# A change to a kernel

A Trainium2 kernel in Tile for eight cores. Each change is traced through the code before it is run; then its result is given, and at the end why.

## The inputs

From the reference program:

~~~python
D_MODEL = 1024
BATCH = 1
SEQ = 1024
DEPTH = 1
CHUNK = 64
Q_BLOCK = 128
EPS = 1e-6
DIFF_HEADS = 8
DIFF_DH = 64
DIFF_W = DIFF_HEADS * 2 * DIFF_DH
CH_HEADS = 8
CH_DH = 64
CH_W = CH_HEADS * CH_DH
CH_LEFT = 8
REL_CLIP = 128
PEER_HEADS = 8
PEER_NKEYS = 128
PEER_NEXP = PEER_NKEYS * PEER_NKEYS
PEER_DKEY = 128
PEER_TOPK = 16
PEER_BLOCK = 128
IN_SIZES = (DIFF_W, DIFF_W, DIFF_W, CH_W, CH_W, CH_W, D_MODEL, D_MODEL)
IN_COLS = sum(IN_SIZES)
IN_SPLITS = tuple(int(s) for s in np.cumsum(IN_SIZES)[:-1])
kernel_name = "hybrid_diffattn_chunkattn_peer"
_drawn_inputs = setup_float32
def setup_float32(seed: int = 0) -> dict:
    key = jax.random.key(0)
    ks = jax.random.split(key, 20)
    n = jax.random.normal
    f32 = jnp.float32
    L, D = DEPTH, D_MODEL
    return {
        "x": n(ks[0], (BATCH, SEQ, D), f32),
        "norm1_w": 1.0 + 0.02 * n(ks[1], (L, D), f32),
        "w_in": n(ks[2], (L, D, IN_COLS), f32) * D ** -0.5,
        "b_gate": 0.01 * n(ks[3], (L, 2 * D), f32),
        "diff_lq1": 0.1 * n(ks[4], (L, DIFF_DH), f32),
        "diff_lk1": 0.1 * n(ks[5], (L, DIFF_DH), f32),
        "diff_lq2": 0.1 * n(ks[6], (L, DIFF_DH), f32),
        "diff_lk2": 0.1 * n(ks[7], (L, DIFF_DH), f32),
        "diff_subln_w": 1.0 + 0.02 * n(ks[8], (L, 2 * DIFF_DH), f32),
        "chunk_rel_bias": 0.1 * n(ks[9], (L, CH_HEADS, 2 * REL_CLIP + 1), f32),
        "w_branch_diff": n(ks[10], (L, DIFF_W, D), f32) * DIFF_W ** -0.5,
        "w_branch_chunk": n(ks[11], (L, CH_W, D), f32) * CH_W ** -0.5,
        "w_out": n(ks[12], (L, D, D), f32) * D ** -0.5,
        "norm2_w": 1.0 + 0.02 * n(ks[13], (L, D), f32),
        "peer_wq": n(ks[14], (L, D, PEER_HEADS * PEER_DKEY), f32) * D ** -0.5,
        "peer_keys": n(ks[15], (L, PEER_HEADS, 2, PEER_NKEYS, PEER_DKEY // 2), f32) * (PEER_DKEY // 2) ** -0.5,
        "peer_u": n(ks[16], (L, PEER_NEXP, D), f32) * D ** -0.5,
        "peer_v": n(ks[17], (L, PEER_NEXP, D), f32) * D ** -0.5,
        "final_norm_w": 1.0 + 0.02 * n(ks[18], (D,), f32),
    }
def setup_float32(seed=0):
    import zlib
    import numpy as np
    out = dict(_drawn_inputs(seed))
    spreads = {}
    factors = {'norm1_w': 3.607,
     'b_gate': 8.0,
     'diff_lk1': 4.352,
     'diff_lq2': 4.58,
     'diff_subln_w': 6.741,
     'chunk_rel_bias': 8.0,
     'norm2_w': 8.0,
     'peer_wq': 4.093,
     'peer_keys': 4.087,
     'peer_u': 4.519,
     'peer_v': 4.069,
     'final_norm_w': 2.907}
    for name, (base, spread) in spreads.items():
        noise = np.random.default_rng([zlib.crc32(name.encode()), seed]).standard_normal(out[name].shape)
        drawn = base * np.exp(spread * noise) if base else spread * noise
        out[name] = __import__('jax').numpy.asarray(drawn.astype(out[name].dtype))
    for name, factor in factors.items():
        out[name] = (out[name] * factor).astype(out[name].dtype)
    return out
def setup_inputs():
    return {k: jnp.asarray(v).astype(jnp.bfloat16) for k, v in setup_float32(0).items()}
~~~

## The kernel

This version passes the check below. Parts that the changes do not touch are left out, as marked.

~~~python
import numpy as np
import ml_dtypes
# ... lines 3 to 9 stand in the diff
GROUPS = [list(range(8))]
NEG = -1e30
EPS = 1e-6
LAM_INIT = 0.2
def input_shard_spec():
    return {}
def _tables():
    k = np.arange(1024)
    pos = np.zeros((8, 2, 1024), np.float32)
    cor = np.zeros((8, 128, 128), np.float32)
    q = np.arange(128)[:, None]
    kk = np.arange(128)[None, :]
    for h in range(8):
        sl = 2.0 ** -(h + 1)
        pos[h, 0] = sl * (k // 32 * 32)
        pos[h, 1] = sl * (k % 32)
        cor[h] = np.where(kk // 64 > q // 64, NEG, np.where(kk > q, -2.0 * sl * (kk - q), 0.0))
    m4 = np.where((q >= 64) & (kk < 64), NEG, 0.0)
# ... lines 28 to 143 stand in the diff
    nc = tc.nc
    pid = nc.partition_id()
    x, w_in = ins["x"][0], ins["w_in"][0]
    out = outs[0][0]
    pos_np, cor_np, msk_np = _tables()
    pos_d = nc.inline_tensor(pos_np, name="c_pos")
    cor_d = nc.inline_tensor(cor_np, name="c_cor")
    msk_d = nc.inline_tensor(msk_np, name="c_msk")
    tab = np.array([(a << 4) | b for a, b in PAIRS], np.int32)
    tab_d = nc.inline_tensor(np.ascontiguousarray(np.broadcast_to(tab, (128, 50))), name="c_tab")
    tn_d = nc.dram_tensor("toep", [128, 768], BF)
    LIMIT = 207 * 1024
    with tc.sbuf_pool(name="mem", bufs=1) as mem, tc.psum_pool(name="ps", bufs=1) as pp:
# ... lines 157 to 166 left out
        for nm, kb, ph in BIG:
            reserved[nm] = find(int(kb * 1024), ph)
        def T(shape, dtype, name, ph):
            size = int(np.prod(shape[1:])) * (2 if dtype in (BF, F16) else 4)
            size = (size + 31) // 32 * 32
            off = reserved[name] if name in reserved else find(size, ph)
            return mem.tile(list(shape), dtype, name=name, offset=off)
        rots = {}
        def R(shape, dtype, name, bufs, ph):
            if name not in rots:
                rots[name] = [0, [T(shape, dtype, f"{name}_{i}", ph) for i in range(bufs)]]
            rots[name][0] += 1
            return rots[name][1][rots[name][0] % bufs]
        def ps2(name="s2"):
            return pp.tile([128, 1024], F32, name=name, tag="s2", bufs=2)
        def ps1(shape=(128, 512), dtype=F32, name="t1"):
# ... lines 183 to 198 stand in the diff
        junk = T([128, 1024], BF, "junk", (0, 6))
        iof = T([128, 128], F32, "iof", (0, 0))
        nc.gpsimd.iota(iof[:], pattern=[[1, 128]], base=0, channel_multiplier=0, allow_small_or_imprecise_dtypes=True)
        iop = T([128, 1], F32, "iop", (0, 0))
        nc.gpsimd.iota(iop[:], pattern=[[1, 1]], base=0, channel_multiplier=1, allow_small_or_imprecise_dtypes=True)
        iot = T([128, 128], I32, "iot", (0, 3))
        nc.gpsimd.iota(iot[:], pattern=[[1, 128]], base=0, channel_multiplier=0)
        idb = T([128, 128], BF, "idb", (0, 6))
        nc.vector.tensor_scalar(out=idb[:], in0=iof[:], scalar1=iop[:], scalar2=None, op0=ALU.is_equal)
        idh = T([128, 128], F16, "idh", (0, 6))
        nc.vector.tensor_copy(out=idh[:], in_=idb[:])
        idf = T([128, 128], F32, "idf", (0, 6))
        nc.vector.tensor_copy(out=idf[:], in_=idb[:])
        onef = T([128, 128], F32, "onef", (0, 1.5))
# ... lines 213 to 221 stand in the diff
        n1r = T([8, 128], BF, "n1r", (0, 0))
        nc.sync.dma_start(out=n1r[:], in_=ins["norm1_w"][0].rearrange("(a p) -> a p", p=128))
        def load_w(j):
            c0, wd = [None, (1024, 128), (3072, 64), (3584, 64)][j]
# ... lines 226 to 280 stand in the diff
        tabi = T([128, 50], I32, "tabi", (0, 3))
        nc.sync.dma_start(out=tabi[:], in_=tab_d[:])
        Wg3 = wv3[:, :, 4608:6656]
        for i in range(4):
# ... lines 285 to 291 stand in the diff
            nc.vector.tensor_scalar(out=tmp, in0=ss, scalar1=1.0 / n, scalar2=EPS, op0=ALU.mult, op1=ALU.add)
            nc.gpsimd.tensor_tensor(out=dst, in0=tmp, in1=mhalf[:, 0:dst.shape[1]], op=ALU.pow)
        w1p = ps1([128, 8], BF, "w1p")
        nc.tensor.transpose(w1p[:], n1r[:], idb[0:8, 0:8])
        w1c = T([128, 8], F32, "w1c", (0, 2))
        nc.vector.tensor_copy(out=w1c[:], in_=w1p[:])
        ss = T([128, 9], F32, "ss", (0, 2))
        rs = T([128, 9], F32, "rs", (0, 2))
        rt = T([128, 9], F32, "rt", (0, 0))
        rsb = T([128, 1024], F32, "rsb", (0, 0.5))
# ... lines 302 to 312 stand in the diff
            rp = ps2("rp")[:, 0:512]
            for i in range(4):
                dg = R([128, 128], F32, "dg", 2, (0, 0))
                nc.vector.tensor_scalar(out=dg[:], in0=idf[:], scalar1=rs[:, hf * 4 + i:hf * 4 + i + 1], scalar2=None, op0=ALU.mult)
                nc.tensor.matmul(rp[:, i * 128:(i + 1) * 128], lhsT=onef[:], rhs=dg[:], start=True, stop=True)
            nc.scalar.copy(out=rsb[:, hf * 512:(hf + 1) * 512], in_=rp)
        L, H = slice(0, 64), slice(64, 128)
        def project(col, hf, ps):
            store_qk(col, hf, project_mm(col, hf, ps))
# ... lines 322 to 362 stand in the diff
                nc.tensor.matmul(pv[:], lhsT=xT[:, d, i * 128:(i + 1) * 128], rhs=Wv[:, d, :], start=d == 0, stop=d == 7)
# ... lines 364 to 379 stand in the diff
            square_x(i)
        nc.scalar.activation(out=junk[:], in_=xo[:], func=AF.Square, accum_out=ss[:, 8:9])
        spread_rs(1)
        rsqrt_mean(rs[:, 8:9], ss[:, 8:9], 1024.0, rt[:, 8:9])
        lp = T([128, 2, 64], F32, "lp", (0, 1))
        ld = T([128, 2], F32, "ld", (0, 1))
        lam = T([128, 1], F32, "lam", (0, 1))
        for i in range(2):
            nc.vector.tensor_tensor(out=lp[:, i, :], in0=lamv[:, 2 * i, :], in1=lamv[:, 2 * i + 1, :], op=ALU.mult)
        nc.vector.reduce_sum(out=ld[:], in_=lp[:], axis=AX.X)
        le = T([128, 2], F32, "le", (0, 1))
        nc.scalar.activation(out=le[:], in_=ld[:], func=AF.Exp)
        nc.vector.tensor_tensor(out=lam[:], in0=le[:, 1:2], in1=le[:, 0:1], op=ALU.subtract)
        nc.vector.tensor_scalar(out=lam[:], in0=lam[:], scalar1=-LAM_INIT, scalar2=None, op0=ALU.add)
        cc = relr[:, 256:257]
        nc.vector.tensor_tensor(out=BT[:, 4, :], in0=T0[:], in1=msk[:, 1, :], op=ALU.add)
        nc.vector.tensor_tensor(out=BT[:, 0, :], in0=msk[:, 0, :], in1=cc.broadcast_to([128, 128]), op=ALU.add)
        nc.vector.tensor_copy(out=BT[:, 1:3, :], in_=cc.unsqueeze(2).broadcast_to([128, 2, 128]))
        cp = ps1([128, 24], BF, "cp")
        nc.tensor.transpose(cp[:], colr[0:24, :], idb[0:24, 0:24])
        colc = T([128, 24], F32, "colc", (0, 2))
        nc.vector.tensor_scalar(out=colc[:, 0:16], in0=cp[:, 0:16], scalar1=0.5, scalar2=None, op0=ALU.mult)
        nc.vector.tensor_copy(out=colc[:, 16:24], in_=cp[:, 16:24])
        osd = T([128, 8, 128], F16, "osd", (0.4, 2))
        osc = T([128, 8, 64], F16, "osc", (0.4, 2))
        ofd = T([128, 8, 128], F32, "ofd", (0.4, 1))
# ... lines 406 to 411 left out
        def softmax_T(s, n, qb, j):
            nb = n // 128
            nc.vector.reduce_max(out=mx[:, qb, j:j + 1], in_=s[:, 0:n], axis=AX.X, negate=True)
            p = R([128, 1024], F16, "p", 2, (0.4, 1))
            nc.scalar.activation(out=p[:, 0:n], in_=s[:, 0:n], func=AF.Exp, bias=mx[:, qb, j:j + 1], accum_out=zz[:, qb, j:j + 1])
            nc.vector.reciprocal(out=zr[:, qb, j:j + 1], in_=zz[:, qb, j:j + 1])
            pt = ps1([128, 8, 128], F16, "pt")
            for b in range(nb):
                nc.tensor.transpose(pt[:, b, :], p[:, b * 128:(b + 1) * 128], idh[:])
            pT = R([128, 8, 128], F16, "pT", 2, (0.4, 1))
            if (qb + j) % 2 == 0:
                nc.scalar.copy(out=pT[:, 0:nb, :], in_=pt[:, 0:nb, :])
# ... lines 424 to 426 left out
        def attend(qb):
            qs = slice(qb * 128, (qb + 1) * 128)
            n = (qb + 1) * 128
            po = ps1([128, 320], F32, "po")
            for j in range(2):
                s = ps2()
# ... lines 433 to 440 stand in the diff
                for b in range(qb + 1):
                    nc.tensor.matmul(po[:, j * 128:(j + 1) * 128], lhsT=pT[:, b, :], rhs=Vt[:, b, 0:128], start=b == 0, stop=b == qb)
            b0 = max(0, qb - 4)
            nb = qb + 1 - b0
            n = nb * 128
# ... lines 446 to 453 stand in the diff
            for b in range(nb):
                nc.tensor.matmul(po[:, 256:320], lhsT=pT[:, b, :], rhs=Vt[:, b0 + b, 128:192], start=b == 0, stop=b == nb - 1)
            t1 = R([128, 128], F32, "t1", 2, (0.4, 1))
            nc.vector.tensor_scalar(out=t1[:], in0=po[:, 0:128], scalar1=zr[:, qb, 0:1], scalar2=None, op0=ALU.mult)
            t2 = R([128, 128], F32, "t2", 2, (0.4, 1))
            nc.vector.tensor_scalar(out=t2[:], in0=po[:, 128:256], scalar1=zr[:, qb, 1:2], scalar2=lam[:], op0=ALU.mult, op1=ALU.mult)
            nc.vector.tensor_tensor(out=ofd[:, qb, :], in0=t1[:], in1=t2[:], op=ALU.add)
            nc.scalar.activation(out=junk[:, 0:128], in_=ofd[:, qb, :], func=AF.Square, accum_out=oss[:, qb:qb + 1])
            rsqrt_mean(ors[:, qb:qb + 1], oss[:, qb:qb + 1], 128.0, ort[:, qb:qb + 1])
            nc.vector.tensor_scalar(out=osc[:, qb, :], in0=po[:, 256:320], scalar1=zr[:, qb, 2:3], scalar2=None, op0=ALU.mult)
            nc.vector.scalar_tensor_tensor(out=osd[:, qb, :], in0=ofd[:, qb, :], scalar=ors[:, qb:qb + 1], in1=subw8[:],
                                           op0=ALU.mult, op1=ALU.mult)
        subw8 = T([128, 128], F32, "subw8", (0, 1))
# ... lines 467 to 472 stand in the diff
            values(i, psf)
        for qb in range(4, 8):
            attend(qb)
        with tc.manual_schedule(engines={mybir.EngineType.PE}):
            ord_ = T([128, 8, 128], F16, "ord", (0.6, 2))
            orc = T([128, 8, 64], F16, "orc", (0.6, 2))
# ... lines 479 to 482 left out
            with tc.collective(replica_groups=GROUPS, shared_outs=[ord_[:], orc[:]], sems=2) as cl:
                i0 = cl.remote_dma_broadcast_einops(orc[:], osc[:], remote_sem=cl.sems[0], rearrange="R p S f -> S p R f")
                i1 = cl.remote_dma_broadcast_einops(ord_[:], osd[:], remote_sem=cl.sems[1], rearrange="R p S f -> S p R f")
                cl.wait_inc(cl.sems[0], i0, acquire=[orc[:]])
                cl.wait_inc(cl.sems[1], i1, acquire=[ord_[:]])
            wbd = T([128, 8, 1024], BF, "wbd", (0.6, 2))
            wbc = T([128, 4, 1024], BF, "wbc", (0.6, 2))
            wot = T([128, 8, 1024], BF, "wot", (0.6, 2))
            wq = T([128, 8, 1024], BF, "wq", (0.6, 3))
            nc.sync.dma_start(out=wbd[:], in_=ins["w_branch_diff"][0].rearrange("(a p) c -> p a c", p=128))
            nc.sync.dma_start(out=wbc[:], in_=ins["w_branch_chunk"][0].rearrange("(a p) c -> p a c", p=128))
            nc.sync.dma_start(out=wot[:], in_=ins["w_out"][0].rearrange("(a p) c -> p a c", p=128))
            nc.sync.dma_start(out=wq[:], in_=ins["peer_wq"][0].rearrange("(a p) c -> p a c", p=128))
            w1x = w1c[:].unsqueeze(2)
            rpo = psf([128, 128], F32, "rpo")
            dgo = T([128, 128], F32, "dgo", (0.6, 1.5))
            nc.gpsimd.tensor_scalar(out=dgo[:], in0=idf[:], scalar1=rs[:, 8:9], scalar2=None, op0=ALU.mult)
            nc.tensor.matmul(rpo[:], lhsT=onef[:], rhs=dgo[:], start=True, stop=True)
            xw = T([128, 8, 128], F32, "xw", (0.6, 1.5))
            nc.gpsimd.tensor_tensor(out=xw[:], in0=xoT[:], in1=w1x.broadcast_to([128, 8, 128]), op=ALU.mult)
            xgT = T([128, 8, 128], F16, "xgT", (0.6, 2))
            nc.vector.tensor_tensor(out=xgT[:], in0=xw[:], in1=rpo[:].unsqueeze(1).broadcast_to([128, 8, 128]), op=ALU.mult)
            gt = T([128, 16, 128], F16, "gt", (0.6, 2))
            def gate(c4):
                pg = (psf if c4 < 2 else ps1)([128, 4, 128], F32, "pg")
                for i in range(4):
                    c = c4 * 4 + i
                    for d in range(8):
                        nc.tensor.matmul(pg[:, i, :], lhsT=Wg[:, d, c * 128:(c + 1) * 128], rhs=xgT[:, d, :], start=d == 0, stop=d == 7)
                for i in range(4):
                    c = c4 * 4 + i
                    nc.scalar.activation(out=gt[:, c, :], in_=pg[:, i, :], func=AF.Tanh, scale=0.5, bias=colc[:, c:c + 1])
            KBD = T([128, 8, 256], BF, "KBD", (0.6, 3))
            nc.gpsimd.memset(KBD[:], 0.0)
# ... lines 517 to 519 left out
            nc.vector.tensor_copy(out=KBD[0:64, :, 0:128], in_=tk[0:64, :, :])
            nc.vector.tensor_copy(out=KBD[64:128, :, 128:256], in_=tk[64:128, :, :])
            for c4 in range(4):
                gate(c4)
            odT = T([128, 8, 128], F16, "odT", (2, 2))
            ocT = T([128, 4, 128], F16, "ocT", (2, 2))
            tp = ps1([128, 4, 128], F16, "tpc")
            for h in range(4):
                nc.tensor.transpose(tp[:, h, :], orc[:, 2 * h:2 * h + 2, :].rearrange("p a b -> p (a b)"), idh[:])
            nc.scalar.copy(out=ocT[:], in_=tp[:])
            tp = ps1([128, 8, 128], F16, "tpo")
            for h in range(8):
                nc.tensor.transpose(tp[:, h, :], ord_[:, h, :], idh[:])
            nc.vector.tensor_copy(out=odT[:], in_=tp[:])
            mgT = T([128, 8, 128], F16, "mgT", (2, 2))
            for c4 in range(2):
                pd = ps1([128, 4, 128], F32, "pd")
                for i in range(4):
                    cs = slice((c4 * 4 + i) * 128, (c4 * 4 + i + 1) * 128)
                    for h in range(8):
                        nc.tensor.matmul(pd[:, i, :], lhsT=wbd[:, h, cs], rhs=odT[:, h, :], start=h == 0, stop=h == 7)
                pc = ps1([128, 4, 128], F32, "pc")
                for i in range(4):
                    cs = slice((c4 * 4 + i) * 128, (c4 * 4 + i + 1) * 128)
                    for h in range(4):
                        nc.tensor.matmul(pc[:, i, :], lhsT=wbc[:, h, cs], rhs=ocT[:, h, :], start=h == 0, stop=h == 3)
                c8 = slice(c4 * 4, c4 * 4 + 4)
                m1 = R([128, 4, 128], F32, "m1", 2, (2, 2))
                m2 = R([128, 4, 128], F32, "m2", 2, (2, 2))
# ... lines 549 to 555 stand in the diff
            h1w = T([128, 8, 128], F32, "h1w", (2, 2))
            sq = T([128, 8, 128], BF, "sq", (2, 2))
            h1h = T([128, 8, 128], F16, "h1h", (2, 3))
            pss = ps1([128, 128], F32, "pss")
            pst = psf([128, 1], F32, "pst")
            for c4 in range(2):
                c8 = slice(c4 * 4, c4 * 4 + 4)
                pw = ps1([128, 4, 128], F32, "pw")
                for i in range(4):
                    cs = slice((c4 * 4 + i) * 128, (c4 * 4 + i + 1) * 128)
                    for d in range(8):
                        nc.tensor.matmul(pw[:, i, :], lhsT=wot[:, d, cs], rhs=mgT[:, d, :], start=d == 0, stop=d == 7)
                nc.vector.scalar_tensor_tensor(out=h1T[:, c8, :], in0=pw[:], scalar=0.5, in1=xoT[:, c8, :], op0=ALU.mult, op1=ALU.add)
                nc.scalar.activation(out=sq[:, c8, :], in_=h1T[:, c8, :], func=AF.Square)
                nc.vector.tensor_tensor(out=h1w[:, c8, :], in0=h1T[:, c8, :], in1=colc[:, 16 + c4 * 4:20 + c4 * 4].unsqueeze(2).broadcast_to([128, 4, 128]), op=ALU.mult)
                nc.scalar.copy(out=h1h[:, c8, :], in_=h1w[:, c8, :])
            for i in range(8):
                nc.tensor.matmul(pss[:], lhsT=oneb[:], rhs=sq[:, i, :], start=i == 0, stop=i == 7)
            for i in range(8):
# ... lines 575 to 582 stand in the diff
            x2A = [T([128, 8, 8, 64], F16, f"x2A{i}", (1.6, 5)) for i in range(2)]
            with tc.collective(replica_groups=GROUPS, shared_outs=[x2A[0][:], x2A[1][:]], sems=2) as cl:
                incs = []
                for i in range(2):
                    ts_ = slice(i * 64, (i + 1) * 64)
                    nc.vector.reciprocal(out=rq[:, ts_], in_=rq[:, ts_])
                    nc.vector.tensor_tensor(out=x2T[:, i, :, :], in0=h1w[:, :, ts_], in1=rq[:, ts_].unsqueeze(1).broadcast_to([128, 8, 64]), op=ALU.mult)
                    incs.append(cl.remote_dma_broadcast_einops(x2A[i][:].rearrange("p r a b -> p r (a b)"), x2T[:, i, :, :].rearrange("p a b -> p (a b)"),
                                                               remote_sem=cl.sems[i], repeat="R p f -> S p R f"))
                for i in range(2):
                    cl.wait_inc(cl.sems[i], incs[i], acquire=[x2A[i][:]])
            hR = T([128, 8, 128], F32, "hR", (1.6, 3.9))
            exchange(hR[:], h1T[:], rearrange="R p S f -> S p R f")
            hg = [T([128, 2, 8, 128], BF, f"hg{i}", (3, 6)) for i in range(8)]
            phs = {}
            def hidden(lo, hi):
                for u in range(lo, hi):
                    e, hf = u // 2, u % 2
# ... lines 601 to 607 stand in the diff
        with tc.manual_schedule(engines={mybir.EngineType.PE, mybir.EngineType.Activation}):
            qT = T([128, 8, 128], F16, "qT", (3, 3))
            for hh in range(2):
                pq = ps1(name="pqq")
                for i in range(4):
                    h = hh * 4 + i
                    for d in range(8):
                        nc.tensor.matmul(pq[:, i * 128:(i + 1) * 128], lhsT=wq[:, d, h * 128:(h + 1) * 128], rhs=h1h[:, d, :], start=d == 0, stop=d == 7)
                nc.scalar.copy(out=qT[:, hh * 4:hh * 4 + 4, :].rearrange("p a b -> p (a b)"), in_=pq[:])
            ioX = T([128, 128, 16], BF, "ioX", (3, 4.9))
            nc.gpsimd.iota(ioX[:], pattern=[[1, 128], [0, 16]], base=0, channel_multiplier=0, allow_small_or_imprecise_dtypes=True)
            ioA = T([128, 16, 128], BF, "ioA", (3, 3.9))
            nc.gpsimd.iota(ioA[:], pattern=[[1, 16], [0, 128]], base=0, channel_multiplier=0, allow_small_or_imprecise_dtypes=True)
            sk = T([128, 8, 256], I32, "sk", (3, 3.9))
            for hh in range(4):
                sp = ps1([128, 512], F32, "sp")
                for i in range(2):
                    nc.tensor.matmul(sp[:, i * 256:(i + 1) * 256], lhsT=qT[:, hh * 2 + i, :], rhs=KBD[:, hh * 2 + i, :], start=True, stop=True)
                nc.vector.scalar_tensor_tensor(
                    out=sk[:, hh * 2:hh * 2 + 2, :].rearrange("p h (f n) -> p (h f) n", n=128),
                    in0=sp[:].bitcast(I32).rearrange("p (g n) -> p g n", n=128), scalar=-128,
                    in1=iot[:].unsqueeze(1).broadcast_to([128, 4, 128]), op0=ALU.bitwise_and, op1=ALU.bitwise_or)
            skf = sk[:].bitcast(F32)
            top = T([128, 2, 8, 16], F32, "top", (3, 3.9))
            for h in range(8):
                for f in range(2):
                    src = skf[:, h, f * 128:(f + 1) * 128]
                    nc.vector.max(out=top[:, f, h, 0:8], in_=src)
                    rp_ = R([128, 128], F32, "mrep", 4, (3, 3.9))
# ... lines 637 to 640 left out
            c0 = 0
            for a in range(5):
                w = 16 // (a + 1)
                nc.vector.tensor_tensor(out=cand[:, :, c0:c0 + w], in0=v1[:, :, a:a + 1].broadcast_to([128, 8, w]), in1=v2[:, :, 0:w], op=ALU.add)
                c0 += w
            nc.vector.tensor_tensor(out=cand[:, :, c0:c0 + 6].rearrange("p h (a b) -> p h a b", b=2),
                                    in0=v1[:, :, 5:8].unsqueeze(3).broadcast_to([128, 8, 3, 2]),
                                    in1=v2[:, :, 0:2].unsqueeze(2).broadcast_to([128, 8, 3, 2]), op=ALU.add)
            c0 += 6
            nc.vector.tensor_tensor(out=cand[:, :, c0:c0 + 8], in0=v1[:, :, 8:16], in1=v2[:, :, 0:1].broadcast_to([128, 8, 8]), op=ALU.add)
            ci = cand[:].bitcast(I32)
            nc.vector.scalar_tensor_tensor(out=ci, in0=ci, scalar=-256, in1=tabi[:].unsqueeze(1).broadcast_to([128, 8, 50]),
                                           op0=ALU.bitwise_and, op1=ALU.bitwise_or)
            tv = T([128, 8, 16], F32, "tv", (3, 3.9))
            for h in range(8):
                nc.vector.max(out=tv[:, h, 0:8], in_=cand[:, h, :])
                rp_ = R([128, 50], F32, "mrep2", 4, (3, 3.9))
# ... lines 658 to 660 left out
            hRt = T([128, 8, 128], F32, "hRt", (3, 6))
            for k in range(2):
                pr = ps1([128, 4, 128], F32, "pr")
                for i in range(4):
                    nc.tensor.matmul(pr[:, i, :], lhsT=hR[:, 4 * k + i, :], rhs=idf[:], start=True, stop=True)
# ... lines 666 to 717 left out
        with tc.manual_schedule(engines={mybir.EngineType.PE, mybir.EngineType.Activation, mybir.EngineType.DVE}):
# ... lines 719 to 758 left out
            def columns(r, dh):
                cs = slice(dh * 512, (dh + 1) * 512)
# ... lines 761 to 800 left out
~~~

## The check

Each version is built for the chip and then run in the instruction-level simulator with its race detector on. The run must end, and the outputs must be finite and agree with the reference within bounds. A version can fail by a data race, a semaphore race, a deadlock, NaN or inf, wrong values, a read of memory that it has not written, or a refusal by the build. The simulator fills memory that was never written with NaN and refuses most reads of bytes that still belong to an earlier tile. Tile gives a tile its slot at its first write; tiles of one tag take their slots in the order in which the code first writes them, while other ready work may be reordered; a deadlock over slots is found when the kernel is built.

## Change 1, to the kernel above

~~~diff
--- before.py
+++ after.py
@@ -3,7 +3,7 @@
 import concourse.bass as bass
 from concourse import mybir
 DT = mybir.dt
-BF, F16, F32, I32 = DT.bfloat16, DT.float16, DT.float32, DT.int32
+BF, F16, F32, I32, FR = DT.bfloat16, DT.float16, DT.float32, DT.int32, DT.float32r
 ALU = mybir.AluOpType
 AF = mybir.ActivationFunctionType
 AX = mybir.AxisListType
@@ -28,116 +28,113 @@
     m0 = np.where((q < 64) & (kk >= 64), NEG, 0.0)
     msk = np.stack([m4, m0], 1)
     b = lambda a: np.ascontiguousarray(a.astype(ml_dtypes.bfloat16))
-    return b(pos), b(cor), b(msk)
+    return pos, b(cor), b(msk)
 BIG = [
     ('Wg', 32, (0, 2)),
-    ('Gr3', 8, (4, 6)),
+    ('xT', 16, (0, 0.5)),
+    ('xR', 16, (0, 0.5)),
+    ('wbd', 16, (0.6, 2)),
+    ('wot', 16, (0.6, 2)),
+    ('wq', 16, (0.6, 3)),
+    ('Wf', 12, (0, 0.5)),
+    ('uT0', 8, (0.2, 5)),
+    ('uT1', 8, (0.2, 5)),
+    ('uT2', 8, (0.2, 5)),
+    ('uT3', 8, (0.2, 5)),
+    ('X', 8, (0, 0)),
+    ('sx', 8, (0, 0)),
     ('wbc', 8, (0.6, 2)),
+    ('x2A0', 8, (1.6, 5)),
+    ('x2A1', 8, (1.6, 5)),
+    ('sk', 8, (3, 3.9)),
+    ('V0', 8, (4, 6)),
+    ('V1', 8, (4, 6)),
     ('V2', 8, (4, 6)),
-    ('x2A1', 8, (1.6, 5)),
-    ('wot', 16, (0.6, 2)),
-    ('wbd', 16, (0.6, 2)),
-    ('hg7', 4, (3, 6)),
-    ('uT', 32, (0, 5)),
-    ('X', 16, (0, 0)),
-    ('Gr1', 8, (4, 6)),
-    ('junk', 2, (0, 6)),
-    ('hg4', 4, (3, 6)),
-    ('xT', 16, (0, 0.5)),
-    ('hg1', 4, (3, 6)),
-    ('hRt', 4, (3, 6)),
     ('V3', 8, (4, 6)),
-    ('wq', 16, (0.6, 3)),
+    ('Gs0', 8, (4, 5)),
     ('Gs1', 8, (4, 5)),
     ('Gr0', 8, (4, 6)),
+    ('Gr1', 8, (4, 6)),
+    ('Gr2', 8, (4, 6)),
+    ('Gr3', 8, (4, 6)),
+    ('Wraw', 6, (0, 0)),
+    ('q_0', 4, (0, 1)),
+    ('k_0', 4, (0, 1)),
+    ('q_1', 4, (0, 1)),
+    ('k_1', 4, (0, 1)),
+    ('qc', 4, (0, 1)),
+    ('kc', 4, (0, 1)),
+    ('rsb', 4, (0, 0.5)),
+    ('ofd', 4, (0.4, 1)),
+    ('xw', 4, (0.6, 1.5)),
     ('gt', 4, (0.6, 2)),
-    ('Gs0', 8, (4, 5)),
+    ('KBD', 4, (0.6, 3)),
+    ('h1T', 4, (2, 3)),
+    ('h1w', 4, (2, 2)),
+    ('hR', 4, (1.6, 3.9)),
+    ('hg0', 4, (3, 6)),
+    ('hg1', 4, (3, 6)),
     ('hg2', 4, (3, 6)),
-    ('V0', 8, (4, 6)),
-    ('h1T', 4, (2, 3)),
-    ('hR', 4, (1.6, 3.9)),
+    ('hg3', 4, (3, 6)),
+    ('hg4', 4, (3, 6)),
+    ('hg5', 4, (3, 6)),
+    ('hg6', 4, (3, 6)),
+    ('hg7', 4, (3, 6)),
+    ('ioX', 4, (3, 4.9)),
+    ('ioA', 4, (3, 3.9)),
+    ('hRt', 4, (3, 6)),
+    ('eq0', 4, (3, 3.9)),
+    ('eq1', 4, (3, 3.9)),
     ('At_0', 4, (4, 4.9)),
-    ('Gr2', 8, (4, 6)),
+    ('At_1', 4, (4, 4.9)),
+    ('Bt_0', 4, (4, 4.9)),
+    ('Bt_1', 4, (4, 4.9)),
+    ('Wvr', 3, (0, 0)),
+    ('Wv', 3, (0, 0.5)),
     ('Vt', 3, (0, 1)),
-    ('V1', 8, (4, 6)),
+    ('ya0', 2.03125, (5.5, 6)),
+    ('ya1', 2.03125, (5.5, 6)),
+    ('ya2', 2.03125, (5.5, 6)),
+    ('ya3', 2.03125, (5.5, 6)),
+    ('ya4', 2.03125, (5.5, 6)),
+    ('ya5', 2.03125, (5.5, 6)),
+    ('ya6', 2.03125, (5.5, 6)),
+    ('ya7', 2.03125, (5.5, 6)),
+    ('junk', 2, (0, 6)),
+    ('xo', 2, (0, 0)),
+    ('xoT', 2, (0, 2)),
     ('keyr', 2, (0, 2)),
-    ('rsb', 4, (0, 0.5)),
-    ('KBD', 4, (0.6, 3)),
-    ('eq0', 4, (3, 3.9)),
-    ('Bt_1', 4, (4, 4.9)),
-    ('xw', 4, (0.6, 1.5)),
-    ('hg3', 4, (3, 6)),
-    ('sk', 8, (3, 3.9)),
-    ('Wlo', 6, (0, 0.5)),
-    ('ofd', 4, (0.4, 1)),
-    ('Wv', 3, (0, 0.5)),
-    ('Whi', 6, (0, 0.5)),
-    ('ioX', 4, (3, 4.9)),
-    ('hg6', 4, (3, 6)),
-    ('x2A0', 8, (1.6, 5)),
+    ('osd', 2, (0.4, 2)),
+    ('p_0', 2, (0.4, 1)),
+    ('p_1', 2, (0.4, 1)),
+    ('pT_0', 2, (0.4, 1)),
+    ('pT_1', 2, (0.4, 1)),
+    ('ord', 2, (0.6, 2)),
+    ('xgT', 2, (0.6, 2)),
+    ('odT', 2, (2, 2)),
+    ('mgT', 2, (2, 2)),
+    ('m1_0', 2, (2, 2)),
+    ('m1_1', 2, (2, 2)),
+    ('m2_0', 2, (2, 2)),
+    ('m2_1', 2, (2, 2)),
+    ('sq', 2, (2, 2)),
+    ('h1h', 2, (2, 3)),
+    ('x2T', 2, (2, 3)),
+    ('qT', 2, (3, 3)),
+    ('Or0', 2, (5.5, 6)),
+    ('Or1', 2, (5.5, 6)),
     ('Or2', 2, (5.5, 6)),
-    ('ioA', 4, (3, 3.9)),
-    ('eq1', 4, (3, 3.9)),
-    ('kc1', 2, (0, 1)),
-    ('qc1', 2, (0, 1)),
-    ('k2_0', 2, (0, 1)),
-    ('q1_0', 2, (0, 1)),
-    ('xoT', 2, (0, 2)),
-    ('ya6', 2.03125, (5.5, 6)),
-    ('h1w', 4, (2, 2)),
+    ('Or3', 2, (5.5, 6)),
     ('Or4', 2, (5.5, 6)),
-    ('At_1', 4, (4, 4.9)),
-    ('pT_0', 2, (0.4, 1)),
-    ('xgT', 2, (0.6, 2)),
-    ('pT_1', 2, (0.4, 1)),
-    ('ya0', 2.03125, (5.5, 6)),
-    ('Wraw', 6, (0, 0)),
-    ('qcl', 2, (0, 1)),
-    ('Wvr', 3, (0, 0)),
-    ('k1_0', 2, (0, 1)),
-    ('tf_1', 2, (0, 0.5)),
-    ('ya5', 2.03125, (5.5, 6)),
-    ('x2T', 2, (2, 3)),
-    ('ya2', 2.03125, (5.5, 6)),
-    ('odT', 2, (2, 2)),
+    ('Or5', 2, (5.5, 6)),
+    ('Or6', 2, (5.5, 6)),
+    ('Or7', 2, (5.5, 6)),
+    ('Ob_0', 2, (6, 6)),
+    ('Ob_1', 2, (6, 6)),
+    ('Ob_2', 2, (6, 6)),
     ('yo_0', 2, (6, 6)),
-    ('m1_0', 2, (2, 2)),
-    ('hg5', 4, (3, 6)),
-    ('Bt_0', 4, (4, 4.9)),
-    ('Ob_1', 2, (6, 6)),
-    ('hg0', 4, (3, 6)),
-    ('h1h', 2, (2, 3)),
-    ('Or7', 2, (5.5, 6)),
-    ('Or1', 2, (5.5, 6)),
-    ('mgT', 2, (2, 2)),
-    ('qT', 2, (3, 3)),
-    ('m2_1', 2, (2, 2)),
-    ('Or6', 2, (5.5, 6)),
-    ('ord', 2, (0.6, 2)),
-    ('Or3', 2, (5.5, 6)),
-    ('Or5', 2, (5.5, 6)),
-    ('xo', 2, (0, 0)),
-    ('k1_1', 2, (0, 1)),
-    ('p_0', 2, (0.4, 1)),
-    ('ya3', 2.03125, (5.5, 6)),
-    ('ya1', 2.03125, (5.5, 6)),
-    ('m2_0', 2, (2, 2)),
-    ('p_1', 2, (0.4, 1)),
     ('yo_1', 2, (6, 6)),
-    ('ya7', 2.03125, (5.5, 6)),
-    ('osd', 2, (0.4, 2)),
-    ('sq', 2, (2, 2)),
-    ('q1_1', 2, (0, 1)),
-    ('tf_0', 2, (0, 0.5)),
-    ('q2_1', 2, (0, 1)),
-    ('Ob_0', 2, (6, 6)),
     ('yo_2', 2, (6, 6)),
-    ('ya4', 2.03125, (5.5, 6)),
-    ('k2_1', 2, (0, 1)),
-    ('Or0', 2, (5.5, 6)),
-    ('q2_0', 2, (0, 1)),
-    ('m1_1', 2, (2, 2)),
-    ('Ob_2', 2, (6, 6)),
 ]
 PAIRS = [(a, b) for a in range(16) for b in range(16 // (a + 1))]
 def kernel(tc, ins, outs):
@@ -183,16 +180,19 @@
             return pp.tile(list(shape), dtype, name=name, tag="t1", bufs=3)
         def psf(shape=(128, 512), dtype=F32, name="f"):
             return pp.tile(list(shape), dtype, name=name, tag="f", bufs=1)
-        uT = T([128, 8, 2048], BF, "uT", (0, 5))
+        uT = [T([128, 8, 512], BF, f"uT{i}", (0.2, 5)) for i in range(4)]
         Wg = T([128, 8, 2048], BF, "Wg", (0, 2))
-        X = T([128, 8, 1024], BF, "X", (0, 0))
+        X = T([128, 4, 1024], BF, "X", (0, 0))
+        sx = T([128, 8, 512], BF, "sx", (0, 0))
         xT = T([128, 8, 1024], BF, "xT", (0, 0.5))
         Wraw = T([128, 8, 384], BF, "Wraw", (0, 0))
-        Whi = T([128, 8, 384], BF, "Whi", (0, 0.5))
-        Wlo = T([128, 8, 384], BF, "Wlo", (0, 0.5))
+        Wf = T([128, 8, 384], FR, "Wf", (0, 0.5))
+        xR = T([128, 8, 512], FR, "xR", (0, 0.5))
         QK = {}
-        for nm in (["q1_0", "q2_0", "k1_0", "k2_0", "q1_1", "q2_1", "k1_1", "k2_1", "qc1", "qcl", "kc1"]):
-            QK[nm] = T([128, 1024], BF, nm, (0, 1))
+        for nm in ("q_0", "k_0", "q_1", "k_1"):
+            QK[nm] = T([128, 1024], FR, nm, (0, 1))
+        for nm in ("qc", "kc"):
+            QK[nm] = T([64, 1024], FR, nm, (0, 1))
         Wvr = T([128, 8, 192], BF, "Wvr", (0, 0))
         Wv = T([128, 8, 192], F16, "Wv", (0, 0.5))
         Vt = T([128, 8, 192], F16, "Vt", (0, 1))
@@ -213,9 +213,10 @@
         nc.gpsimd.memset(onef[:], 1.0)
         oneb = T([128, 128], BF, "oneb", (0, 2))
         nc.gpsimd.memset(oneb[:], 1.0)
-        qs2 = T([128, 1], F32, "qs2", (0, 1))
-        nc.gpsimd.memset(qs2[0:64, :], 0.125)
-        nc.gpsimd.memset(qs2[64:128, :], 1.0)
+        epsc = T([128, 1], F32, "epsc", (0, 2))
+        nc.gpsimd.memset(epsc[:], EPS)
+        warm = T([128, 1], F32, "warm", (0, 2))
+        nc.scalar.activation(out=warm[:], in_=epsc[:], func=AF.Sqrt)
         mhalf = T([128, 16], F32, "mhalf", (0, 6))
         nc.gpsimd.memset(mhalf[:], -0.5)
         wv3 = w_in.rearrange("(a p) c -> p a c", p=128)
@@ -226,55 +227,53 @@
             d0 = [0, 128, 256, 320][j]
             nc.sync.dma_start(out=Wraw[:, :, d0:d0 + wd], in_=wv3[:, :, bass.ds(pid * wd + c0, wd)])
         def load_x(i):
-            nc.sync.dma_start(out=X[:, i, :], in_=x[i * 128:(i + 1) * 128, :])
+            nc.sync.dma_start(out=X[:, i - 4, :], in_=x[i * 128:(i + 1) * 128, :])
         def load_xT(t0, t1):
             nc.sync.dma_start_transpose(out=xT[:, :, t0:t1], in_=x[t0:t1, :])
-        load_xT(0, 128)
+        relr = T([128, 257], BF, "relr", (0, 1))
+        ext = T([128, 512], BF, "ext", (0, 0))
+        cor = T([128, 128], BF, "cor", (0, 1))
+        msk = T([128, 2, 128], BF, "msk", (0, 1))
+        lamv = T([128, 4, 64], BF, "lamv", (0, 1))
+        posf = pos_d[:].rearrange("h r k -> (h r) k")
+        for nm, p0 in (("k_0", 64), ("k_1", 0)):
+            nc.gpsimd.memset(QK[nm][p0:p0 + 64, :].bitcast(F32), 0.0)
+        for nm, p0 in (("q_0", 64), ("q_1", 0)):
+            nc.gpsimd.memset(QK[nm][p0:p0 + 64, :].bitcast(F32), 1.0)
         for i in range(2):
             nc.sync.dma_start(out=Wraw[:, 4 * i:4 * i + 4, 0:128], in_=wv3[:, 4 * i:4 * i + 4, bass.ds(pid * 128, 128)])
+        load_xT(0, 128)
         load_xT(128, 256)
         load_xT(256, 512)
         load_w(1)
+        nc.sync.dma_start(out=relr[:], in_=ins["chunk_rel_bias"][0][bass.ds(pid, 1), :].broadcast_to([128, 257]))
+        for nm, p0 in (("k_0", 64), ("k_1", 0)):
+            nc.sync.dma_start(out=QK[nm][p0:p0 + 2, :].bitcast(F32), in_=posf[bass.ds(pid * 2, 2), :])
+        nc.sync.dma_start(out=cor[:], in_=cor_d[:].rearrange("h q k -> (h q) k")[bass.ds(pid * 128, 128), :])
         load_w(2)
         load_w(3)
-        for i in range(4):
-            load_x(i)
         nc.sync.dma_start(out=Wvr[:, :, 0:128], in_=wv3[:, :, bass.ds(pid * 128 + 2048, 128)])
         nc.sync.dma_start(out=Wvr[:, :, 128:192], in_=wv3[:, :, bass.ds(pid * 64 + 4096, 64)])
+        nc.gpsimd.tensor_copy(out=ext[:, 0:127], in_=relr[:, 256:257].broadcast_to([128, 127]))
+        nc.gpsimd.tensor_copy(out=ext[:, 127:384], in_=relr[:, ::-1])
+        nc.gpsimd.tensor_copy(out=ext[:, 384:512], in_=relr[:, 0:1].broadcast_to([128, 128]))
+        nc.sync.dma_start(out=msk[:], in_=msk_d[:])
+        for i, nm in enumerate(["diff_lq1", "diff_lk1", "diff_lq2", "diff_lk2"]):
+            nc.sync.dma_start(out=lamv[:, i, :], in_=ins[nm][0:1, :].broadcast_to([128, 64]))
         load_xT(512, 1024)
+        nc.sync.dma_start(out=tn_d[:, 0:512], in_=ext[:])
         for i in range(4, 8):
             load_x(i)
-        relr = T([128, 257], BF, "relr", (0, 1))
-        nc.sync.dma_start(out=relr[:], in_=ins["chunk_rel_bias"][0][bass.ds(pid, 1), :].broadcast_to([128, 257]))
-        posf = pos_d[:].rearrange("h r k -> (h r) k")
-        for nm, p0 in (("k2_0", 64), ("k2_1", 0)):
-            nc.gpsimd.memset(QK[nm][p0:p0 + 64, :], 0.0)
-        for nm, p0 in (("q2_0", 64), ("q2_1", 0)):
-            nc.gpsimd.memset(QK[nm][p0:p0 + 64, :], 1.0)
-        for nm, p0 in (("k2_0", 64), ("k2_1", 0)):
-            nc.sync.dma_start(out=QK[nm][p0:p0 + 2, :], in_=posf[bass.ds(pid * 2, 2), :])
-        cor = T([128, 128], BF, "cor", (0, 1))
-        nc.sync.dma_start(out=cor[:], in_=cor_d[:].rearrange("h q k -> (h q) k")[bass.ds(pid * 128, 128), :])
-        msk = T([128, 2, 128], BF, "msk", (0, 1))
-        nc.sync.dma_start(out=msk[:], in_=msk_d[:])
-        lamv = T([128, 4, 64], BF, "lamv", (0, 1))
-        for i, nm in enumerate(["diff_lq1", "diff_lk1", "diff_lq2", "diff_lk2"]):
-            nc.sync.dma_start(out=lamv[:, i, :], in_=ins[nm][0:1, :].broadcast_to([128, 64]))
+        BT = T([128, 5, 128], BF, "BT", (0, 1))
+        T0 = T([128, 128], BF, "T0", (0, 1))
+        nc.sync.dma_start(out=T0[:], in_=bass.AP(tn_d, 255, [[767, 128], [1, 128]]))
+        nc.sync.dma_start(out=BT[:, 3, :], in_=bass.AP(tn_d, 127, [[767, 128], [1, 128]]))
         subw = T([128, 128], BF, "subw", (0, 1))
         nc.sync.dma_start(out=subw[:], in_=ins["diff_subln_w"][0:1, :].broadcast_to([128, 128]))
-        ext = T([128, 512], BF, "ext", (0, 0))
-        nc.vector.tensor_copy(out=ext[:, 0:127], in_=relr[:, 256:257].broadcast_to([128, 127]))
-        nc.vector.tensor_copy(out=ext[:, 127:384], in_=relr[:, ::-1])
-        nc.vector.tensor_copy(out=ext[:, 384:512], in_=relr[:, 0:1].broadcast_to([128, 128]))
-        nc.sync.dma_start(out=tn_d[:, 0:512], in_=ext[:])
         xo = T([128, 1024], BF, "xo", (0, 0))
         nc.sync.dma_start(out=xo[:], in_=x[bass.ds(pid * 128, 128), :])
         xoT = T([128, 8, 128], BF, "xoT", (0, 2))
         nc.sync.dma_start_transpose(out=xoT[:], in_=x[bass.ds(pid * 128, 128), :])
-        BT = T([128, 5, 128], BF, "BT", (0, 1))
-        T0 = T([128, 128], BF, "T0", (0, 1))
-        nc.sync.dma_start(out=T0[:], in_=bass.AP(tn_d, 255, [[767, 128], [1, 128]]))
-        nc.sync.dma_start(out=BT[:, 3, :], in_=bass.AP(tn_d, 127, [[767, 128], [1, 128]]))
         colr = T([32, 128], BF, "colr", (0, 2))
         nc.sync.dma_start(out=colr[0:16, :], in_=ins["b_gate"][0].rearrange("(a p) -> a p", p=128))
         nc.sync.dma_start(out=colr[16:24, :], in_=ins["norm2_w"][0].rearrange("(a p) -> a p", p=128))
@@ -285,7 +284,7 @@
             nc.sync.dma_start(out=Wg[:, 2 * i:2 * i + 2, :], in_=Wg3[:, 2 * i:2 * i + 2, :])
         v3 = ins["peer_v"][0].rearrange("(c p) d -> p c d", p=128)
         for i in range(4):
-            nc.sync.dma_start_transpose(out=uT[:, :, i * 512:(i + 1) * 512], in_=ins["peer_u"][0][bass.ds(pid * 2048 + i * 512, 512), :])
+            nc.sync.dma_start_transpose(out=uT[i][:], in_=ins["peer_u"][0][bass.ds(pid * 2048 + i * 512, 512), :])
         keyr = T([128, 8, 2, 64], BF, "keyr", (0, 2))
         nc.sync.dma_start(out=keyr[:], in_=ins["peer_keys"][0].rearrange("h f n d -> n h f d"))
         def rsqrt_mean(dst, ss, n, tmp):
@@ -302,11 +301,9 @@
         def split_w(col):
             cs = slice(col * 128, (col + 1) * 128)
             for d in range(8):
-                nc.scalar.activation(out=Whi[:, d, cs], in_=Wraw[:, d, cs], func=AF.Copy, scale=w1c[:, d:d + 1])
-                nc.vector.scalar_tensor_tensor(out=Wlo[:, d, cs], in0=Wraw[:, d, cs], scalar=w1c[:, d:d + 1], in1=Whi[:, d, cs],
-                                               op0=ALU.mult, op1=ALU.subtract)
+                nc.scalar.activation(out=Wf[:, d, cs], in_=Wraw[:, d, cs], func=AF.Copy, scale=w1c[:, d:d + 1])
         def square_x(i):
-            nc.scalar.activation(out=junk[:], in_=X[:, i, :], func=AF.Square, accum_out=ss[:, i:i + 1])
+            nc.scalar.activation(out=junk[:], in_=X[:, i - 4, :], func=AF.Square, accum_out=ss[:, i:i + 1])
         def spread_rs(hf):
             sl = slice(hf * 4, hf * 4 + 4)
             rsqrt_mean(rs[:, sl], ss[:, sl], 1024.0, rt[:, sl])
@@ -322,41 +319,22 @@
         def project_mm(col, hf, ps):
             sl = slice(hf * 512, (hf + 1) * 512)
             pq = ps(name="pq")
-            for t0, step in ((0, 128), (128, 128), (256, 256)) if col == 0 and hf == 0 else ((0, 512),):
+            for t0, step in ((0, 256), (256, 256)) if col == 0 and hf == 0 else ((0, 512),):
                 for d in range(8):
-                    for k, W in enumerate((Whi, Wlo)):
-                        nc.tensor.matmul(pq[:, t0:t0 + step], lhsT=W[:, d, col * 128:(col + 1) * 128], rhs=xT[:, d, hf * 512 + t0:hf * 512 + t0 + step],
-                                         start=(d == 0 and k == 0), stop=(d == 7 and k == 1))
+                    nc.tensor.matmul(pq[:, t0:t0 + step], lhsT=Wf[:, d, col * 128:(col + 1) * 128], rhs=xR[:, d, t0:t0 + step],
+                                     start=d == 0, stop=d == 7)
             return pq
         def store_qk(col, hf, pq):
             sl = slice(hf * 512, (hf + 1) * 512)
-            tf = R([128, 512], F32, "tf", 2, (0, 0.5))
-            sc = (0.125, None, qs2[:, 0:1])[col]
-            if sc is None:
-                nc.vector.tensor_tensor(out=tf[:], in0=pq[:], in1=rsb[:, sl], op=ALU.mult)
+            if col == 0:
+                for j, nat in enumerate((L, H)):
+                    nc.vector.scalar_tensor_tensor(out=QK[f"q_{j}"][nat, sl], in0=pq[nat, :], scalar=0.125, in1=rsb[nat, sl], op0=ALU.mult, op1=ALU.mult)
+            elif col == 1:
+                for j, nat in enumerate((L, H)):
+                    nc.vector.tensor_tensor(out=QK[f"k_{j}"][nat, sl], in0=pq[nat, :], in1=rsb[nat, sl], op=ALU.mult)
             else:
-                nc.vector.scalar_tensor_tensor(out=tf[:], in0=pq[:], scalar=sc, in1=rsb[:, sl], op0=ALU.mult, op1=ALU.mult)
-            if col == 0:
-                for j, (nat, oth) in enumerate(((L, H), (H, L))):
-                    a, b = QK[f"q1_{j}"], QK[f"q2_{j}"]
-                    nc.scalar.copy(out=a[nat, sl], in_=tf[nat, :])
-                    (nc.gpsimd if hf or j else nc.vector).tensor_tensor(out=b[nat, sl], in0=tf[nat, :], in1=a[nat, sl], op=ALU.subtract)
-                    nc.vector.tensor_copy(out=a[oth, sl], in_=a[nat, sl])
-            elif col == 1:
-                for j, (nat, oth) in enumerate(((L, H), (H, L))):
-                    a, b = QK[f"k1_{j}"], QK[f"k2_{j}"]
-                    nc.scalar.copy(out=a[nat, sl], in_=tf[nat, :])
-                    nc.vector.tensor_copy(out=b[nat, sl], in_=a[nat, sl])
-                    nc.vector.tensor_tensor(out=a[oth, sl], in0=tf[nat, :], in1=a[nat, sl], op=ALU.subtract)
-            else:
-                qc1, qcl, kc1 = QK["qc1"], QK["qcl"], QK["kc1"]
-                nc.scalar.copy(out=qc1[L, sl], in_=tf[L, :])
-                nc.gpsimd.tensor_tensor(out=qcl[L, sl], in0=tf[L, :], in1=qc1[L, sl], op=ALU.subtract)
-                nc.vector.tensor_copy(out=qc1[H, sl], in_=qc1[L, sl])
-                kh = R([128, 512], BF, "kh", 2, (0, 0.5))
-                nc.scalar.copy(out=kh[H, :], in_=tf[H, :])
-                nc.vector.tensor_copy(out=kc1[L, sl], in_=kh[H, :])
-                (nc.gpsimd if hf else nc.vector).tensor_tensor(out=kc1[H, sl], in0=tf[H, :], in1=kh[H, :], op=ALU.subtract)
+                nc.vector.scalar_tensor_tensor(out=QK["qc"][:, sl], in0=pq[L, :], scalar=0.125, in1=rsb[L, sl], op0=ALU.mult, op1=ALU.mult)
+                nc.vector.tensor_tensor(out=QK["kc"][:, sl], in0=pq[H, :], in1=rsb[H, sl], op=ALU.mult)
         def values(i, ps):
             pv = ps([128, 192], F32, "pv")
             for d in range(8):
@@ -364,16 +342,30 @@
             nc.vector.tensor_scalar(out=Vt[:, i, :], in0=pv[:], scalar1=rs[:, i:i + 1], scalar2=None, op0=ALU.mult)
         with tc.manual_schedule(engines={mybir.EngineType.PE, mybir.EngineType.Activation, mybir.EngineType.DVE, mybir.EngineType.Pool}):
             split_w(0)
-            split_w(1)
-            split_w(2)
-            for i in range(4):
-                square_x(i)
-            pqs = [project_mm(col, 0, ps1) for col in range(3)]
-            spread_rs(0)
+            pieces = ((0, 128), (128, 256), (256, 512))
+            for a, b in pieces:
+                nc.vector.tensor_copy(out=xR[:, :, a:b], in_=xT[:, :, a:b])
+                nc.scalar.activation(out=sx[:, :, a:b], in_=xT[:, :, a:b], func=AF.Square)
+            for col in (1, 2):
+                for d in range(8):
+                    cs = slice(col * 128, (col + 1) * 128)
+                    nc.vector.tensor_scalar(out=Wf[:, d, cs], in0=Wraw[:, d, cs], scalar1=w1c[:, d:d + 1], scalar2=None, op0=ALU.mult)
+            pqs = [project_mm(0, 0, ps1)]
+            rp = ps2("rp")[:, 0:512]
+            for d in range(8):
+                nc.tensor.matmul(rp, lhsT=oneb[:], rhs=sx[:, d, :], start=d == 0, stop=d == 7)
+            nc.scalar.activation(out=rsb[:, 0:512], in_=rp, func=AF.Sqrt, scale=1.0 / 1024, bias=epsc[:])
+            nc.vector.reciprocal(out=rsb[:, 0:512], in_=rsb[:, 0:512])
             for d in range(8):
                 nc.gpsimd.tensor_scalar(out=Wv[:, d, :], in0=Wvr[:, d, :], scalar1=w1c[:, d:d + 1], scalar2=None, op0=ALU.mult)
-            for col in range(3):
-                store_qk(col, 0, pqs[col])
+            pqs += [project_mm(col, 0, ps1) for col in (1, 2)]
+            prs = ps2("prs")[:, 0:4]
+            for i in range(4):
+                nc.tensor.matmul(prs[:, i:i + 1], lhsT=rsb[0:1, i * 128:(i + 1) * 128], rhs=onef[0:1, 0:1], start=True, stop=True)
+            store_qk(0, 0, pqs[0])
+            nc.vector.tensor_copy(out=rs[:, 0:4], in_=prs)
+            store_qk(1, 0, pqs[1])
+            store_qk(2, 0, pqs[2])
             for i in range(4):
                 values(i, ps1)
         for i in range(4, 8):
@@ -433,8 +425,7 @@
                 for c0 in range(0, n, 512):
                     c1 = min(c0 + 512, n)
                     last = c1 == n
-                    nc.tensor.matmul(s[:, c0:c1], lhsT=QK[f"q1_{j}"][:, qs], rhs=QK[f"k1_{j}"][:, c0:c1], start=True, stop=False)
-                    nc.tensor.matmul(s[:, c0:c1], lhsT=QK[f"q2_{j}"][:, qs], rhs=QK[f"k2_{j}"][:, c0:c1], start=False, stop=not last)
+                    nc.tensor.matmul(s[:, c0:c1], lhsT=QK[f"q_{j}"][:, qs], rhs=QK[f"k_{j}"][:, c0:c1], start=True, stop=not last)
                     if last:
                         nc.tensor.matmul(s[:, n - 128:n], lhsT=idb[:], rhs=cor[:], start=False, stop=True)
                 pT = softmax_T(s, n, qb, j)
@@ -446,8 +437,7 @@
             s = ps2()
             for c0 in range(0, n, 512):
                 c1 = min(c0 + 512, n)
-                nc.tensor.matmul(s[:, c0:c1], lhsT=QK["qc1"][:, qs], rhs=QK["kc1"][:, b0 * 128 + c0:b0 * 128 + c1], start=True, stop=False)
-                nc.tensor.matmul(s[:, c0:c1], lhsT=QK["qcl"][0:64, qs], rhs=QK["kc1"][0:64, b0 * 128 + c0:b0 * 128 + c1], start=False, stop=False)
+                nc.tensor.matmul(s[:, c0:c1], lhsT=QK["qc"][:, qs], rhs=QK["kc"][:, b0 * 128 + c0:b0 * 128 + c1], start=True, stop=False)
                 bt = BT[:].rearrange("p a b -> p (a b)")[:, 640 - n + c0:640 - n + c1]
                 nc.tensor.matmul(s[:, c0:c1], lhsT=idb[:], rhs=bt, start=False, stop=True)
             pT = softmax_T(s, n, qb, 2)
@@ -467,6 +457,8 @@
         nc.gpsimd.tensor_scalar(out=subw8[:], in0=subw[:], scalar1=1.0 - LAM_INIT, scalar2=None, op0=ALU.mult)
         for qb in range(4):
             attend(qb)
+        for i in range(4):
+            nc.gpsimd.tensor_copy(out=xR[:, 2 * i:2 * i + 2, :], in_=xT[:, 2 * i:2 * i + 2, 512:1024])
         for col in range(3):
             project(col, 1, psf)
         for i in range(4, 8):
@@ -549,7 +541,6 @@
                 nc.vector.scalar_tensor_tensor(out=m1[:], in0=gt[:, c8, :], scalar=1.0, in1=pd[:], op0=ALU.add, op1=ALU.mult)
                 nc.vector.scalar_tensor_tensor(out=m2[:], in0=gt[:, 8 + c4 * 4:12 + c4 * 4, :], scalar=1.0, in1=pc[:], op0=ALU.add, op1=ALU.mult)
                 nc.vector.tensor_tensor(out=mgT[:, c8, :], in0=m1[:], in1=m2[:], op=ALU.add)
-            warm = T([128, 1], F32, "warm", (0.6, 2))
             nc.scalar.activation(out=warm[:], in_=gt[:, 15, 0:1], func=AF.Square)
             nc.scalar.activation(out=warm[:], in_=warm[:], func=AF.Sqrt)
             h1T = T([128, 8, 128], F32, "h1T", (2, 3))
@@ -575,8 +566,6 @@
                 nc.tensor.matmul(pst[:], lhsT=sq[:, i, :], rhs=oneb[:, 0:1], start=i == 0, stop=i == 7)
             rst = T([128, 2], F32, "rst", (2, 3.9))
             rsqrt_mean(rst[:, 0:1], pst[:], 1024.0, rst[:, 1:2])
-            epsc = T([128, 1], F32, "epsc", (0.6, 2))
-            nc.gpsimd.memset(epsc[:], EPS)
             rq = T([128, 128], F32, "rq", (2, 2))
             nc.scalar.activation(out=rq[:], in_=pss[:], func=AF.Sqrt, scale=1.0 / 1024, bias=epsc[:])
             x2T = T([128, 2, 8, 64], F16, "x2T", (2, 3))
@@ -601,7 +590,7 @@
                     if hf == 0:
                         phs[e] = ps2("ph")
                     for d in range(8):
-                        nc.tensor.matmul(phs[e][:, hf * 512:(hf + 1) * 512], lhsT=uT[:, d, e * 128:(e + 1) * 128], rhs=x2A[hf][:, :, d, :], start=d == 0, stop=d == 7)
+                        nc.tensor.matmul(phs[e][:, hf * 512:(hf + 1) * 512], lhsT=uT[e // 4][:, d, (e % 4) * 128:(e % 4 + 1) * 128], rhs=x2A[hf][:, :, d, :], start=d == 0, stop=d == 7)
                     if hf == 1:
                         nc.scalar.activation(out=hg[e // 2][:, e % 2, :, :].rearrange("p r (a t) -> p a r t", a=2),
                                              in_=phs[e][:].rearrange("p (a r t) -> p a r t", a=2, r=8), func=AF.Gelu)
~~~

### Trace

1. Hunks in order.
 - `FR` alias added. `_tables` returns `pos` in fp32.
 - `BIG` rewritten: `uT` split into `uT0`..`uT3` with phase (0.2, 5); `Wf`, `xR`, `sx` and new Q/K tiles added; `X` halved.
 - Tile declarations: Q/K, `Wf`, `xR` become float32r, and `qc`/`kc` are 64 partitions.
 - `qs2` gives way to `epsc` and `warm`. DMA order changes and `ext` is built on Pool.
 - uT transposes write four tiles. `split_w` loses its low part; `square_x` reads `X[:, i - 4, :]`.
 - `project_mm` and `store_qk` use one pass. The first-half rms comes from `sx` in PSUM tag s2, with `prs` in s2 too.
 - Score matmuls drop to one float32r pass. `xR` is refilled by Pool. Old `warm`/`epsc` declarations are removed, and `hidden` indexes `uT[e // 4]`.

2. Position rows. The memset writes `QK[nm][p0:p0 + 64, :].bitcast(F32)`, then two rows come from `posf[bass.ds(pid * 2, 2), :]`. Source and destination are both fp32, so the sync queue casts nothing. For j=0, q_0 holds data in 0-63 and ones in 64-127; k_0 holds data in 0-63, positions in 64-65 and zeros above. For j=1 the halves swap. Every row is written, and ones times two position rows gives the old bias. Values such as sl*992 need few bits, so rounding loses nothing.

3. Is `store_qk` legal? For kc both inputs start at partition 64 (`pq[H, :]`, `rsb[H, sl]`) and the output at 0. One input is in PSUM and one in SBUF, so the two-PSUM limit and the hang rule for two SBUF inputs in different quadrants are not met. Each chunk score contracts `qc` and `kc` over partitions 0-63; the bias matmul then closes the group with stop=True.

4. float32r operands. `Wf` and `xR` are written at dtype FR by ScalarE, VectorE or Pool. The memset and DMA rows arrive through an fp32 view; the Trainium skill does not state a builder rule against that, so no fault is drawn. The x values are bf16 and exact; W*w1 keeps more than bf16.

5. First-half norm. `rp` sums `sx[:, d, :]` over eight d with a ones matrix, so each partition holds sum x² per token. Sqrt(scale=1/1024, bias=epsc) and reciprocal give `rsb[:, 0:512]`. `prs[:, i:i+1]` transposes 128 values of row 0 for i=0..3; each is a closed one-matmul group on its own column, so clearing a bank's bits hurts nothing. `rs[:, 0:4]` is copied before `values(0)`. Tag t1 holds three `pq` tiles, its three buffers. `values(0)` takes its slot after `store_qk(0, 0, pqs[0])`. s2 takes `rp`, then `prs`. No cycle there.

6. Second half. Pool refills `xR` with columns 512:1024 after the first project reads; Tile's dependency tracking orders that. `project_mm` with hf=1 reads `xR[:, d, 0:512]`, correct. `square_x(4)` reads X row 0 and `square_x(7)` row 3, matching `load_x`. `hidden` at e=0, 7, 15 reads uT0 at 0, uT1 at 384, uT3 at 384; correct.

7. Space. At phase 0.6-1 the large tiles are about: uT 32, Wg 32, wbd/wot/wq 48, wbc 8, Q/K 24, and about 39 for Vt, ofd, xw, gt, KBD, junk, xoT, keyr, osd, p, pT, ord, xgT. That is 183 KiB, plus roughly 12 of small tiles, under 207 with margin.

8. Phases against code order. uT used to be (0, 5), so no phase-0 tile could share its bytes. With (0.2, 5), any (0, 0) tile may. Which (0, 0) tiles are first written after the uT DMA in the code? `sx`, `rt` and `dg`. `X`, `xo`, `Wraw`, `ext` and `n1r` are first written earlier; a uT DMA can wait for them, because none of their readers needs uT.

9. Where do they land? The body of `find` is left out. Under a lowest-offset fit in BIG order: Wg 0-32, xT 32-48, xR 48-64, wbd/wot 32-64, wq 64-80, Wf 64-76, uT0 80-88, uT1 88-96, uT2 96-104, uT3 104-112, X 76-84, sx 84-92, wbc 112-120. Then Wraw 92-98, Wvr 98-101, xo 101-103, with rsb from 112. The phase-0 gap is 103-112 KiB. iof, iop, n1r and ext fill about 103 to 104.8; `rt` and both `dg` follow, inside uT3.

10. Is `sx` a cycle? Its first write follows `load_xT(0, 128)`, early. uT0 must wait for X, and uT1 for Wraw, whose reads run alongside the sx writes. sx can therefore take its bytes first; this closes on schedule, not on code order.

11. Are `rt` and `dg` a cycle? `spread_rs(0)` is gone, so their first write is in `spread_rs(1)`, after `square_x(7)`. uT3 on that layout waits only for `ext`, whose last reader is the `tn_d[:, 0:512]` DMA, so uT3 can take its bytes well before. `rt` then waits for uT3's release, which needs `hidden`. `hidden` needs `x2A`, then the attention output, then `values(4..7)` reading `rs[:, 4:8]`, which `rsqrt_mean` makes through `rt`. That closes a loop. Were the uT DMAs held in order behind X, `dg` would still come after a pow on Pool, while uT0..uT3 are ready once `square_x(7)` frees X and the Square after it has read `xo`.

12. Other moves: `epsc` is set before the first Sqrt, and `warm` is written before use. ext on Pool reads `relr` after its DMA, and the T0/BT reads follow the tn_d write. No fault.

13. Weighing: arithmetic, operands and PSUM close. The open fault is `rt`/`dg` at (0, 0), first written after uT3, which now begins at 0.2. It bites if `find` fits low, which is not printed. The likeliest failure is a slot deadlock found at build; a different placement would let the kernel pass.

Verdict before the run: it deadlocks (chance of passing: 45 in 100).

### Result

The version deadlocked.

~~~text
concourse.bass_interp.DeadlockException: Deadlock detected!
Tile ioA_1501 (needed by I-1502, InstIota from kernel.py::609) is waiting for a slot of tag 'offset=8192 bytes=4096 bufs=1 align_bytes=32' of pool 'mem' (bufs=1); live tiles on the bytes of that tag's free slots: Wg_111.
Tile sx_113 (needed by I-233, InstActivation from kernel.py::348) is waiting for a slot of tag 'offset=86016 bytes=8192 bufs=1 align_bytes=32' of pool 'mem' (bufs=1); live tiles on the bytes of that tag's free slots: uT0_107, uT1_108.
Tile rt_220 (needed by I-366, InstTensorScalarPtr from kernel.py::291) is waiting for a slot of tag 'offset=107296 bytes=64 bufs=1 align_bytes=32' of pool 'mem' (bufs=1); live tiles on the bytes of that tag's free slots: uT3_110.
Tile wbd_991 (needed by I-995, InstDMACopy from kernel.py::484) is waiting for a slot of tag 'offset=32768 bytes=16384 bufs=1 align_bytes=32' of pool 'mem' (bufs=1); all of that tag's slots are held by xT_114.
Tile wot_993 (needed by I-997, InstDMACopy from kernel.py::486) is waiting for a slot of tag 'offset=49152 bytes=16384 bufs=1 align_bytes=32' of pool 'mem' (bufs=1); all of that tag's slots are held by xR_117.
Tile wq_994 (needed by I-998, InstDMACopy from kernel.py::487) is waiting for a slot of tag 'offset=65536 bytes=16384 bufs=1 align_bytes=32' of pool 'mem' (bufs=1); live tiles on the bytes of that tag's free slots: Wf_116.
If the tiles on a line above must be live at the same time, raise bufs= for their tag or give some of them another tag.
If tiles on the same bytes must be live at the same time, give one of them other bytes, for example with offset= or a larger ring window.
Core 0, ins I-235, InstActivation from kernel.py::348 deadlocked waiting for instruction I-233, InstActivation from kernel.py::348 to start in instruction I-235
Core 0, ins I-237, InstActivation from kernel.py::348 deadlocked waiting for instruction I-235, InstActivation from kernel.py::348 to start in instruction I-237
[cut]
~~~

## Trying a fix

Step 11 holds: `rt_220` waits at 107296 for `uT3_110`. Likewise `sx_113` waits at 86016 for `uT0_107` and `uT1_108`, first written earlier in the code. With (0.2, 5) the transposes must follow every (0, 0) first write; moving them keeps the layout. The message is cut.

~~~diff
--- before.py
+++ after.py
@@ -284,6 +284,4 @@
             nc.sync.dma_start(out=Wg[:, 2 * i:2 * i + 2, :], in_=Wg3[:, 2 * i:2 * i + 2, :])
         v3 = ins["peer_v"][0].rearrange("(c p) d -> p c d", p=128)
-        for i in range(4):
-            nc.sync.dma_start_transpose(out=uT[i][:], in_=ins["peer_u"][0][bass.ds(pid * 2048 + i * 512, 512), :])
         keyr = T([128, 8, 2, 64], BF, "keyr", (0, 2))
         nc.sync.dma_start(out=keyr[:], in_=ins["peer_keys"][0].rearrange("h f n d -> n h f d"))
@@ -374,4 +372,6 @@
         spread_rs(1)
         rsqrt_mean(rs[:, 8:9], ss[:, 8:9], 1024.0, rt[:, 8:9])
+        for i in range(4):
+            nc.sync.dma_start_transpose(out=uT[i][:], in_=ins["peer_u"][0][bass.ds(pid * 2048 + i * 512, 512), :])
         lp = T([128, 2, 64], F32, "lp", (0, 1))
         ld = T([128, 2], F32, "ld", (0, 1))
~~~

After the move, `sx`, `rt` and both `dg` tiles are written and last used before the `uT` transposes in the code, so each `uT` tile waits only for work that needs no `uT`. No size, phase or offset changes, so the space total stays. `hidden` still comes far later. The main risk is a fault in the float32r operands or their precision that the deadlock hid; left-out lines add a smaller one. Chance of passing: 76 in 100.

The patched version passed the check.

The run confirms that the new place of the four transposes closes the `sx` and `rt` waits, and that no float32r fault lay behind them; the patched version was not run on a chip. The patch cures the fault and gives up only the transposes' early place. The cause's "must follow every (0, 0) first write" is too wide: only tiles on the same bytes matter. Ending `sx`, `rt` and `dg` past 0.2 instead is untried.

## Why change 1 failed

The deciding rule is that, of tiles placed by offset that overlap, the first writes are kept in code order, each waiting for the last use of the tiles written earlier on its bytes. So a tile written first must not need the later one to finish. Here it did: the last reader of uT is `hidden`, which needs `x2A`, hence the attention output, hence `rsb` (made from `sx`) and `rs[:, 4:8]` (made through `rt`). The kernel before the change was protected by `('uT', 32, (0, 5))`, which shared nothing with phase 0.

On a chip. The build stops while the instructions are being ordered, so no program exists and nothing reaches a chip.

The trace in hindsight. The forecast was right. Steps 8 and 11 decided it: the phase change, then `rt` waiting for uT3. Step 9 took the unseen `find` to be a lowest fit, and the message bears it out: `sx` lies at 84 KiB, and iof, iop, n1r and ext from 103 KiB end at exactly the printed offset of `rt`.

Step 10 is false: "sx can therefore take its bytes first". The `uT` transposes stand earlier in the code, so uT0 and uT1 came first on those bytes, whatever the schedule.

Step 13 is incomplete in "The open fault is `rt`/`dg`": `sx` is a second, separate cycle. The patched version has neither. The doubt about placement is settled for `sx` and `rt`; `dg` is not named in the printed message.

To carry over. When a change delays a tile's phase start so that others may share its bytes, list every sharing tile and compare first writes in code order; a sharing tile first written later, on which any use of the long-lived tile depends, closes a cycle.
